# Tidying the four-layer hybrid kernel: unused arena carve, parameters and a local removed, long lines wrapped

A Trainium2 kernel in raw Bass, reviewed for correctness before it was run.

## The reference

~~~python
import jax, jax.numpy as jnp
from jax import lax
import numpy as np
D_MODEL = 1024
BATCH = 1
SEQ = 512
DEPTH = 4
N_MIXERS = 3
N_A_LAYERS = (DEPTH + 2) // 3
N_B_LAYERS = (DEPTH + 1) // 3
N_C_LAYERS = DEPTH // 3
NORM_EPS = 1e-6
NEG_BIG = -1e30
LB_FLOOR = 1e-30
A_WIDTH = D_MODEL
A_HEAD_DIM = 128
A_HEADS = A_WIDTH // A_HEAD_DIM
A_CHUNK = 64
B_HEAD_DIM = 64
B_HEADS = D_MODEL // B_HEAD_DIM
B_WIDTH = B_HEADS * B_HEAD_DIM
DILATED_GROUPS = ((128, 1), (512, 4), (2048, 16))
B_N_GROUPS = len(DILATED_GROUPS)
ALIBI_MAX_EXP = 8.0
C_WIDTH = D_MODEL
C_CHUNK = 128
C_GROUPS = 8
C_GROUP_DIM = C_WIDTH // C_GROUPS
kernel_name = 'hybrid_hgrn2_dilated_gmlp'
def rms_norm(x, w):
    xf = x.astype(jnp.float32)
    y = xf * lax.rsqrt(jnp.mean(xf * xf, axis=-1, keepdims=True) + NORM_EPS)
    return (y * w.astype(jnp.float32)).astype(x.dtype)
def layer_norm(x, w, b):
    xf = x.astype(jnp.float32)
    mu = jnp.mean(xf, axis=-1, keepdims=True)
    xc = xf - mu
    y = xc * lax.rsqrt(jnp.mean(xc * xc, axis=-1, keepdims=True) + NORM_EPS)
    return (y * w.astype(jnp.float32) + b.astype(jnp.float32)).astype(x.dtype)
def hgrn2_mixer(h, w_in, lower_bound, o_norm_w, w_out):
    bsz, seq, _ = h.shape
    n_chunks = seq // A_CHUNK
    q, f, inp_v, g = jnp.split(h @ w_in, 4, axis=-1)
    f32 = jnp.float32
    q = jax.nn.silu(q.astype(f32))
    f = f.astype(f32)
    lb = lower_bound.astype(f32)
    k = (1.0 - lb) * jax.nn.sigmoid(-f)
    log_f = jnp.logaddexp(jnp.log(jnp.maximum(lb, LB_FLOOR)),
                          jnp.log1p(-lb) + jax.nn.log_sigmoid(f))
    def heads(t):
        return t.reshape(bsz, n_chunks, A_CHUNK, A_HEADS, A_HEAD_DIM).transpose(1, 0, 3, 2, 4)
    xs = (heads(q), heads(k), heads(inp_v.astype(f32)), heads(log_f))
    causal = jnp.tril(jnp.ones((A_CHUNK, A_CHUNK), dtype=bool))
    def chunk_step(state, inp):
        qc, kc, vc, lc = inp
        b = jnp.cumsum(lc, axis=-2)
        diff = b[..., :, None, :] - b[..., None, :, :]
        decay = jnp.exp(jnp.where(causal[:, :, None], diff, NEG_BIG))
        scores = jnp.einsum('bhtk,bhsk,bhtsk->bhts', qc, kc, decay)
        o = scores @ vc + jnp.einsum('bhtk,bhkv->bhtv', qc * jnp.exp(b), state)
        b_last = b[..., -1:, :]
        state = (jnp.exp(b_last[..., 0, :])[..., None] * state
                 + jnp.einsum('bhsk,bhsv->bhkv', kc * jnp.exp(b_last - b), vc))
        return state, o
    state0 = jnp.zeros((bsz, A_HEADS, A_HEAD_DIM, A_HEAD_DIM), f32)
    _, o = lax.scan(chunk_step, state0, xs)
    o = o.transpose(1, 0, 3, 2, 4).reshape(bsz, seq, A_HEADS, A_HEAD_DIM)
    o = rms_norm(o, o_norm_w).reshape(bsz, seq, A_WIDTH)
    y = (o * jax.nn.silu(g.astype(f32))).astype(h.dtype)
    return y @ w_out
def dilated_window_attention(q, k, v, window, dilation, slopes):
    bsz, nh, seq, hd = q.shape
    n_keys = window // dilation
    sub_len = seq // dilation
    n_blk = -(-sub_len // n_keys)
    pad = n_blk * n_keys - sub_len
    def to_blocks(t):
        t = t.reshape(bsz, nh, sub_len, dilation, hd).transpose(0, 1, 3, 2, 4)
        t = jnp.pad(t, ((0, 0), (0, 0), (0, 0), (0, pad), (0, 0)))
        return t.reshape(bsz, nh, dilation, n_blk, n_keys, hd)
    def with_prev(t):
        prev = jnp.pad(t, ((0, 0), (0, 0), (0, 0), (1, 0), (0, 0), (0, 0)))[:, :, :, :-1]
        return jnp.concatenate([prev, t], axis=-2)
    qb = to_blocks(q)
    kb = with_prev(to_blocks(k))
    vb = with_prev(to_blocks(v))
    scores = jnp.einsum('bhrnid,bhrnjd->bhrnij', qb, kb).astype(jnp.float32) * (hd ** -0.5)
    qi = jnp.arange(n_keys)[:, None]
    kj = jnp.arange(2 * n_keys)[None, :]
    dist = n_keys + qi - kj
    key_idx = (jnp.arange(n_blk)[:, None, None] - 1) * n_keys + kj
    valid = (dist >= 0) & (dist <= n_keys) & (key_idx >= 0)
    alibi = -slopes.astype(jnp.float32)[:, None, None, None, None] * (dist * dilation).astype(jnp.float32)
    scores = jnp.where(valid, scores + alibi, NEG_BIG)
    lse = jax.nn.logsumexp(scores, axis=-1)
    p = jnp.exp(scores - lse[..., None])
    o = jnp.einsum('bhrnij,bhrnjd->bhrnid', p.astype(v.dtype), vb)
    o = o.reshape(bsz, nh, dilation, n_blk * n_keys, hd)[:, :, :, :sub_len]
    o = o.transpose(0, 1, 3, 2, 4).reshape(bsz, nh, seq, hd)
    lse = lse.reshape(bsz, nh, dilation, n_blk * n_keys)[..., :sub_len]
    lse = lse.transpose(0, 1, 3, 2).reshape(bsz, nh, seq)
    return o, lse
def dilated_attention_mixer(h, w_in, q_norm_w, k_norm_w, w_out):
    bsz, seq, _ = h.shape
    proj = h @ w_in
    n_qkv = 3 * B_N_GROUPS * B_WIDTH
    qkv = proj[..., :n_qkv].reshape(bsz, seq, B_N_GROUPS, 3, B_HEADS, B_HEAD_DIM)
    g = proj[..., n_qkv:]
    n_total = B_N_GROUPS * B_HEADS
    slopes = jnp.exp2(-ALIBI_MAX_EXP * jnp.arange(1, n_total + 1, dtype=jnp.float32) / n_total)
    slopes = slopes.reshape(B_N_GROUPS, B_HEADS)
    outs, lses = [], []
    for gi, (window, dilation) in enumerate(DILATED_GROUPS):
        q = rms_norm(qkv[:, :, gi, 0], q_norm_w[gi]).transpose(0, 2, 1, 3)
        k = rms_norm(qkv[:, :, gi, 1], k_norm_w[gi]).transpose(0, 2, 1, 3)
        v = qkv[:, :, gi, 2].transpose(0, 2, 1, 3)
        o, lse = dilated_window_attention(q, k, v, window, dilation, slopes[gi])
        outs.append(o)
        lses.append(lse)
    weights = jax.nn.softmax(jnp.stack(lses), axis=0)
    o = jnp.einsum('gbhs,gbhsd->bshd', weights.astype(outs[0].dtype), jnp.stack(outs))
    o = o.reshape(bsz, seq, B_WIDTH)
    y = (o.astype(jnp.float32) * jax.nn.silu(g.astype(jnp.float32))).astype(h.dtype)
    return y @ w_out
def spatial_gating_mixer(h, w_in, v_norm_w, v_norm_b, w_s, b_s, w_out):
    bsz, seq, _ = h.shape
    u, v, g = jnp.split(h @ w_in, 3, axis=-1)
    u = jax.nn.gelu(u)
    v = layer_norm(jax.nn.gelu(v), v_norm_w, v_norm_b)
    v = v.reshape(bsz, seq // C_CHUNK, C_CHUNK, C_GROUPS, C_GROUP_DIM)
    w_causal = w_s * jnp.tril(jnp.ones((C_CHUNK, C_CHUNK), dtype=w_s.dtype))
    s = jnp.einsum('gts,bnsgc->bntgc', w_causal, v) + b_s.T[None, None, :, :, None]
    y = u * s.reshape(bsz, seq, C_WIDTH) * jax.nn.silu(g)
    return y @ w_out
def setup_inputs(seed: int = 0) -> dict:
    key = jax.random.key(seed)
    ks = jax.random.split(key, 16)
    nrm = jax.random.normal
    f32 = jnp.float32
    return {
        'x': nrm(ks[0], (BATCH, SEQ, D_MODEL), f32),
        'norm_w': 1.0 + 0.02 * nrm(ks[1], (DEPTH, D_MODEL), f32),
        'a_w_in': nrm(ks[2], (N_A_LAYERS, D_MODEL, 4 * A_WIDTH), f32) * D_MODEL ** -0.5,
        'a_lower_bounds': 0.1 * nrm(ks[3], (N_A_LAYERS, A_WIDTH), f32),
        'a_o_norm_w': 1.0 + 0.02 * nrm(ks[4], (N_A_LAYERS, A_HEAD_DIM), f32),
        'a_w_out': nrm(ks[5], (N_A_LAYERS, A_WIDTH, D_MODEL), f32) * A_WIDTH ** -0.5,
        'b_w_in': nrm(ks[6], (N_B_LAYERS, D_MODEL, (3 * B_N_GROUPS + 1) * B_WIDTH), f32) * D_MODEL ** -0.5,
        'b_q_norm_w': 1.0 + 0.02 * nrm(ks[7], (N_B_LAYERS, B_N_GROUPS, B_HEAD_DIM), f32),
        'b_k_norm_w': 1.0 + 0.02 * nrm(ks[8], (N_B_LAYERS, B_N_GROUPS, B_HEAD_DIM), f32),
        'b_w_out': nrm(ks[9], (N_B_LAYERS, B_WIDTH, D_MODEL), f32) * B_WIDTH ** -0.5,
        'c_w_in': nrm(ks[10], (N_C_LAYERS, D_MODEL, 3 * C_WIDTH), f32) * D_MODEL ** -0.5,
        'c_v_norm_w': 1.0 + 0.02 * nrm(ks[11], (N_C_LAYERS, C_WIDTH), f32),
        'c_v_norm_b': 0.02 * nrm(ks[12], (N_C_LAYERS, C_WIDTH), f32),
        'c_w_s': nrm(ks[13], (N_C_LAYERS, C_GROUPS, C_CHUNK, C_CHUNK), f32) * C_CHUNK ** -0.5,
        'c_b_s': 1.0 + 0.1 * nrm(ks[14], (N_C_LAYERS, C_GROUPS, C_CHUNK), f32),
        'c_w_out': nrm(ks[15], (N_C_LAYERS, C_WIDTH, D_MODEL), f32) * C_WIDTH ** -0.5,
    }
def reference(x, norm_w, a_w_in, a_lower_bounds, a_o_norm_w, a_w_out,
              b_w_in, b_q_norm_w, b_k_norm_w, b_w_out,
              c_w_in, c_v_norm_w, c_v_norm_b, c_w_s, c_b_s, c_w_out):
    lb_soft = jax.nn.softmax(a_lower_bounds.astype(jnp.float32), axis=0)
    lower_bounds = jnp.cumsum(lb_soft, axis=0) - lb_soft[0]
    for layer in range(DEPTH):
        h = rms_norm(x, norm_w[layer])
        kind, idx = layer % N_MIXERS, layer // N_MIXERS
        if kind == 0:
            y = hgrn2_mixer(h, a_w_in[idx], lower_bounds[idx], a_o_norm_w[idx], a_w_out[idx])
        elif kind == 1:
            y = dilated_attention_mixer(h, b_w_in[idx], b_q_norm_w[idx], b_k_norm_w[idx], b_w_out[idx])
        else:
            y = spatial_gating_mixer(h, c_w_in[idx], c_v_norm_w[idx], c_v_norm_b[idx],
                                     c_w_s[idx], c_b_s[idx], c_w_out[idx])
        x = x + y.astype(x.dtype)
    return x
_drawn_inputs = setup_inputs
def setup_inputs(seed=0):
    import zlib
    import numpy as np
    out = dict(_drawn_inputs(seed))
    spreads = {}
    factors = {'a_lower_bounds': 8.0,
     'a_o_norm_w': 3.845,
     'b_q_norm_w': 8.0,
     'b_k_norm_w': 8.0,
     'c_v_norm_w': 8.0,
     'c_v_norm_b': 8.0}
    for name, (base, spread) in spreads.items():
        noise = np.random.default_rng([zlib.crc32(name.encode()), seed]).standard_normal(out[name].shape)
        drawn = base * np.exp(spread * noise) if base else spread * noise
        out[name] = __import__('jax').numpy.asarray(drawn.astype(out[name].dtype))
    for name, factor in factors.items():
        out[name] = (out[name] * factor).astype(out[name].dtype)
    return out
~~~

## The kernel before

This version passed the check below.

Parts that the change does not touch are left out, as marked.

~~~python
from contextlib import ExitStack
import numpy as np
import concourse.bass as bass
from concourse import mybir
F32 = mybir.dt.float32
F32R = mybir.dt.float32r
U8 = mybir.dt.uint8
ALU = mybir.AluOpType
ACT = mybir.ActivationFunctionType
AX = mybir.AxisListType.X
P = 128
D = 1024
S = 512
KT = D // P
TT = S // P
HEADS = D // P
EPS = 1e-6
LB_FLOOR = 1e-30
RAW = 4
HALF = 3
SLOTS = 2 * HALF + 1
A_PARTS = (1, 0, 2, 3)
B_PARTS = (0, 1, 2, 9, 3, 4, 5, 6, 7, 8)
A_CHUNKS, B_CHUNKS, OUT_CHUNKS = len(A_PARTS), len(B_PARTS), 8
OUT_RING = (0, 1, 3, 4, 2, 5, 6, 4)
OUT_COLUMNS = (0, 1, 2, 3, 4, 5, 7, 6)
WIDE = 4
NARROW = ((0, 0), (0, 1), (1, 0), (1, 1), (0, 2), (1, 2), (0, 3), (1, 3))
OUT_UNITS = WIDE + len(NARROW)
FINAL = tuple(WIDE + 1 + NARROW.index((1, t)) for t in range(4))
C_V_CHUNKS, C_UG_CHUNKS = 8, 16
LEVELS = 7
G_STEPS = LEVELS + 3
SMALL_CONSTANTS = 8
GELU_SCALE = 2 * (2 / np.pi) ** 0.5
MASKED = -3e38
DIL = (1, 4, 16)
WINDOW = (128, 512, 2048)
B_UNITS = 12
B_STEPS = 8
QK_TURNS = (8, 9, 11, 12, 14, 15)
SLOT, SLOT_STEP = 17, 9
LAYER_IN = (HEADS * A_CHUNKS, HEADS * B_CHUNKS, C_V_CHUNKS + C_UG_CHUNKS, HEADS * A_CHUNKS)
IN0 = [sum(LAYER_IN[:n]) + OUT_CHUNKS * n for n in range(4)]
OUT0 = [IN0[n] + LAYER_IN[n] for n in range(4)]
ACC_OF = (HEADS * A_CHUNKS, HEADS * (B_UNITS + 1), 4 * TT + C_UG_CHUNKS, HEADS * A_CHUNKS)
# ... lines 47 to 58 left out
def pair_ring(c):
    return c // 2 % 2 * HALF + c % 2
def c_ring(c):
    last = C_V_CHUNKS + C_UG_CHUNKS - 2
    return pair_ring(c) if c < last else (2, 5)[c - last]
def shape_constants():
# ... lines 65 to 70 left out
    masks[:, :P * TT] = np.tile(np.eye(P, dtype=np.float32), (1, TT))
    for n in range(LEVELS):
# ... lines 73 to 77 left out
        masks[:, at:at + 64 * TT] = np.tile(own.astype(np.float32), (1, TT))
# ... lines 79 to 87 left out
    slopes = np.tile(np.exp2(-8.0 * n / 48).astype(np.float32), (P, 1))
# ... lines 89 to 91 left out
def build(nc, x, norm_w, a_w_in, a_lower_bounds, a_o_norm_w, a_w_out, b_w_in, b_q_norm_w, b_k_norm_w,
# ... lines 93 to 95 left out
    def sb(name, shape, dt=F32):
        return ctx.enter_context(nc.sbuf_tensor(name, shape, dt))
    def sem(name):
        return ctx.enter_context(nc.semaphore(name))
    with ctx:
# ... lines 101 to 130 left out
        a_v, at = carve(at, 2, S)
        a_gate, at = carve(at, 2, S)
        a_sig, at = carve(at, 3, S)
        a_vt, at = carve(at, TT, P)
        a_sd, at = carve(at, TT, P)
# ... lines 136 to 145 left out
        b_raw, at = carve(at, B_UNITS, 256)
        b_qk, at = carve(at, 6, S)
        b_v, at = carve(at, 2, B_UNITS, P)
        b_gate, at = carve(at, 2, S)
        b_eg, at = carve(at, S)
        b_sq, at = carve(at, 256)
        b_s, at = carve(at, 2, 768)
        b_pt, at = carve(at, 2, 768)
        b_dist, at = carve(at, TT * S + 256)
        b_o, at = carve(at, TT, P)
        b_ss, at = carve(at, B_UNITS * 4)
        b_rs, at = carve(at, B_UNITS * 4)
        b_small, at = carve(at, 4, 2)
        slope = sb("slope", [P, 48])
        at = 0
        c_v, at = carve(at, TT, D)
        c_vw, at = carve(at, D)
        c_vb, at = carve(at, D)
        c_ws, at = carve(at, HEADS, P)
        c_wt, at = carve(at, HEADS, P)
        c_bs, at = carve(at, HEADS, P)
        c_sp, at = carve(at, S)
        c_x2, at = carve(at, 2, S)
        c_z, at = carve(at, 2, S)
        c_u, at = carve(at, 2, S)
        c_g, at = carve(at, 2, S)
        c_st, at = carve(at, TT, 12)
        c_mv, at = carve(at, TT, 4)
        causal, at = carve(at, P)
        ps = [ctx.enter_context(nc.psum_tensor(f"ps{n}", [P, S], F32)) for n in range(8)]
        acc = ps[0:2]
        score = ps[2:4]
        turn = ps[4:6]
        obank = ps[6]
        spare = ps[7]
        s_ident = sem("s_ident")
        s_const = sem("s_const")
        s_mask = sem("s_mask")
        s_dist = sem("s_dist")
        s_x = [sem(f"s_x{t}") for t in range(TT)]
        s_normw = sem("s_normw")
        raw_landed = [sem(f"raw_landed{n}") for n in range(RAW)]
        hi_done = sem("hi_done")
        lo_done = sem("lo_done")
# ... lines 190 to 204 left out
        out_ready = sem("out_ready")
        y_done = sem("y_done")
        y_hi = sem("y_hi")
        y_lo = sem("y_lo")
# ... lines 209 to 276 left out
        block = ctx.enter_context(nc.Block())
        def landed(n0, per, j, par, c):
            n = n0 + per * par + c
            return n % RAW, 16 * (n // RAW + 1) + 16 * (2 * per // RAW) * j
        def chunk(n0, per, j, par, c):
            return n0 + per * par + c + 2 * per * j
        def columns(w, col):
# ... lines 284 to 320 left out
        def _(sp):
            def load(slot, src, n):
                if static(n):
                    if n >= RAW:
                        sp.wait_ge(lo_done, n - (RAW - 1))
                    sp.dma_start(raw[:, slot], src).then_inc(raw_landed[slot], 16)
                else:
                    split = sp.to_reg(n - (RAW - 1))
                    sp.dma_start(raw[:, slot], src).wait_op(lo_done, split, "sem-ge").then_inc(raw_landed[slot], 16)
            def load_columns(n0, w, cols):
                for c, col in enumerate(cols):
                    load((n0 + c) % RAW, columns(w, col), n0 + c)
# ... lines 333 to 346 left out
            for n in range(layers):
# ... lines 348 to 353 left out
                if n == 1:
                    sp.wait_ge(y_done, KT)
                    sp.dma_start(b_dist, c_negdist).then_inc(s_dist, 16)
                    load_layer(n, b_w_in[0], B_PARTS)
                if n == 2:
                    sp.wait_ge(y_done, 2 * KT)
                    sp.dma_start(causal, c_causal).then_inc(s_cvec, 16)
                    sp.dma_start(c_ws, c_w_s[0].rearrange("g t s -> t g s")).then_inc(s_cvec, 16)
# ... lines 362 to 373 left out
        def _(pool):
# ... lines 375 to 382 left out
            pool.dma_start(slope[:], c_slopes).then_inc(s_const, 16)
            def split_lo(slot, ring, n):
                pool.wait_ge(hi_done, n + 1)
                nc.gpsimd.tensor_tensor(w_lo[:, ring], raw[:, slot], w_hi[:, ring].bitcast(F32),
# ... lines 387 to 404 left out
        def _(pe):
            def feature_step(bank, ring, k, tokens=slice(0, S)):
                w = (w_hi[:, ring, k, :], w_lo[:, ring, k, :])
                h = (op_hi[:, k, tokens], op_lo[:, k, tokens])
# ... lines 409 to 454 left out
            def lead_in(n):
# ... lines 456 to 468 left out
                if n == 0:
                    pe.wait_ge(h_lo, 6)
                    pe.wait_ge(s_const, 16 * SMALL_CONSTANTS)
                    nc.tensor.transpose(spare[:, 0:24], vec_rows[:], ident[0:24, 0:24]).then_inc(s_vecT, 1)
                if n != 2:
                    pe.wait_ge(h_lo, 8 * n + 8)
# ... lines 475 to 487 left out
            def layer_a(n, idx):
                H0 = HEADS * idx
                def body(j, par, proj, mix, end):
# ... lines 491 to 546 left out
                    def turn_o():
                        pe.wait_ge(on_done, h)
                        if not static(i) or i > 2:
                            pe.wait_ge(y_done, i + (KT * n - 2))
                        for t in range(TT):
                            last = nc.tensor.transpose(turn[1][:, t * P:(t + 1) * P], a_on[:, t], ident[:])
                        last.then_inc(oT_ready, 1)
                    def bank_free(c):
# ... lines 555 to 557 left out
                        if c == 1 and not first:
                            pe.wait_ge(gate_done, i + H0)
                        if c == 2:
                            pe.wait_ge(f_act, i + (H0 + 1))
# ... lines 562 to 579 left out
                    for ks in range(len(A_PARTS) * KT):
                        c, k = divmod(ks, KT)
                        if proj and static(i) and i == 0 and c < 2:
                            last = feature_step(acc[c][:, 256:S], a_ring(par, c), k, slice(256, S))
                            if k == KT - 1:
                                last.then_inc(acc_ready, 1)
                        elif proj:
                            if k == 0:
                                pe.wait_ge(lo_done, chunk(IN0[n], len(A_PARTS), j, par, c) + 1)
                                bank_free(c)
                            last = feature_step(acc[c % 2][:], a_ring(par, c), k)
                            if k == KT - 1:
                                last.then_inc(acc_ready, 1)
# ... lines 593 to 595 left out
            def layer_b(n):
                def body(j, par, proj, mix, end):
                    i = j * 2 + par
                    h = i - 1
                    prev = 1 - par
                    later = not static(h) or h > 0
                    def turn_qk(b):
                        g, part = divmod(b, 2)
                        pe.wait_ge(qn_done, h * 3 + (g + 1))
                        if b >= 2:
                            pe.wait_ge(qkT_done, h * 6 + (b - 1))
                        elif later:
                            pe.wait_ge(y_done, h + KT * n)
                        for t in range(TT):
                            last = nc.tensor.transpose(turn[b % 2][:, t * P:(t + 1) * P],
                                                       b_raw[:, g * 4 + t, part * P:(part + 1) * P], ident[:])
                        last.then_inc(qkT_ready, 1)
                    def scores(a):
                        e, t = divmod(a, TT)
                        head, tile = slice(e * 64, e * 64 + 64), slice(t * P, (t + 1) * P)
                        if a == 0:
                            pe.wait_ge(qkT_done, h * 6 + 6)
                        if a or later:
                            pe.wait_ge(s_biased, h * 8 + a)
                        nc.tensor.matmul(score[0][:], b_qk[head, 0, tile], b_qk[head, 1, :], start=True, stop=True)
                        nc.tensor.matmul(score[1][:, 0:P], b_qk[head, 2, tile], b_qk[head, 3, tile], start=True, stop=True)
                        nc.tensor.matmul(score[1][:, P:2 * P], b_qk[head, 4, tile], b_qk[head, 5, tile],
                                         start=True, stop=True).then_inc(s_ready, 1)
                    def turn_p(a):
                        pe.wait_ge(e_done, h * 8 + (a + 1))
                        if a:
                            pe.wait_ge(pT_act, h * 8 + a)
                            pe.wait_ge(pT_dve, h * 8 + a)
                        for c in range(6):
                            last = nc.tensor.transpose(turn[c // 4][:, c % 4 * P:(c % 4 + 1) * P],
                                                       b_s[:, a % 2, c * P:(c + 1) * P], ident[:])
                        last.then_inc(pT_ready, 1)
                    def values(a):
                        e, t = divmod(a, TT)
                        pe.wait_ge(pT_act, h * 8 + (a + 1))
                        pe.wait_ge(pT_dve, h * 8 + (a + 1))
                        if a >= 2 or later:
                            pe.wait_ge(bo_done, h * 8 + (a - 1))
                        for c in range(6):
                            unit = c if c < 4 else (c - 3) * TT + t
                            last = nc.tensor.matmul((obank, spare)[a % 2][:, 0:64], b_pt[:, a % 2, c * P:(c + 1) * P],
                                                    b_v[:, prev, unit, e * 64:(e + 1) * 64],
                                                    start=(c == 0), stop=(c == 5))
                        last.then_inc(bo_ready, 1)
                    def turn_o():
                        pe.wait_ge(bo_done, h * 8 + 8)
                        for t in range(TT):
                            last = nc.tensor.transpose(turn[0][:, t * P:(t + 1) * P], b_o[:, t], ident[:])
                        last.then_inc(boT_ready, 1)
                    def bank_free(v):
# ... lines 651 to 701 left out
            def layer_c(n):
# ... lines 703 to 708 left out
                def spatial(g):
                    pe.wait_ge(ln_done, TT)
                    pe.wait_ge(cwT_done, 1)
                    if g >= 4:
                        pe.wait_ge(y_done, KT * n + g - 3)
                    for t in range(TT):
                        tile = ps[2 + g % 4][:, t * P:(t + 1) * P]
                        last = nc.tensor.matmul(tile, c_v[:, t, g * P:(g + 1) * P], c_wt[:, g], start=True, stop=True)
                    last.then_inc(sp_ready, 1)
                for p in range(LAYER_IN[n] // 2):
# ... lines 719 to 725 left out
                    for c in range(2):
# ... lines 727 to 733 left out
                        for k in range(KT):
                            last = feature_step(acc[c][:], c_ring(2 * p + c), k)
                        last.then_inc(acc_ready, 1)
                    if p >= 7:
                        spatial(p - 7)
                for g in range(5, HEADS):
                    spatial(g)
                for k in range(KT - 1):
                    wide(n, k, (0, 1))
                for k in range(KT - 1):
                    wide(n, k, (2, 3))
            for t in range(2):
                transpose_x(0, t)
            for n in range(layers):
                lead_in(n)
                if n % 3 == 0:
                    layer_a(n, n // 3)
                elif n == 1:
                    layer_b(n)
                else:
                    layer_c(n)
                output_projection(n)
        @block.scalar
        def _(act):
            def split_hi(slot, landed_at, ring, n):
                act.wait_ge(raw_landed[slot], landed_at)
                nc.scalar.activation(w_hi[:, ring], raw[:, slot], ACT.Copy).then_inc(hi_done, 1)
            def split_chunks(n0, per, j, par, chunks, ring):
                for c in chunks:
                    slot, at = landed(n0, per, j, par, c)
                    split_hi(slot, at, ring(par, c), None)
            def split_pair(n0, p):
                for c in (2 * p, 2 * p + 1):
                    split_hi((n0 + c) % RAW, 16 * ((n0 + c) // RAW + 1), c_ring(c), None)
            def split_out(n, chunks):
                for c in chunks:
                    at = OUT0[n] + c
                    split_hi(at % RAW, 16 * (at // RAW + 1), OUT_RING[c], None)
            def split_first(n, chunks):
                for c in chunks:
                    at = IN0[n] + c
                    split_hi(at % RAW, 16 * (at // RAW + 1), c, None)
            def square(n, t):
                if n == 0:
                    act.wait_ge(s_x[t], 16)
                else:
                    act.wait_ge(x_new, OUT_UNITS * (n - 1) + FINAL[t])
                if TT * n + t >= 2:
                    act.wait_ge(xT_done, 8 * n + 2 * t - 2)
                nc.scalar.activation(xn[:, t % 2], xt[:, t], ACT.Square,
                                     accum_out=stat[:, t:t + 1]).then_inc(ssq_done, 1)
                act.wait_ge(ssq_done, TT * n + t + 1)
                nc.scalar.activation(stat[:, 4 + t:5 + t], stat[:, t:t + 1], ACT.Sqrt, scale=1.0 / D,
                                     bias=eps[:]).then_inc(root_done, 1)
            def norm(n):
                early = n != 1
                for t in range(TT):
                    square(n, t)
                    if n == 0 and t == 2:
                        split_first(0, (0, 1))
# ... lines 794 to 807 left out
            def split_y(n, k):
                act.wait_ge(y_done, KT * n + k + 1)
                nc.scalar.activation(op_hi[:, k], y[:, k], ACT.Copy).then_inc(y_hi, 1)
            def output_chunks(n):
# ... lines 812 to 815 left out
            def layer_a(n, idx):
                H0, A0, per = HEADS * idx, ACC0[n], len(A_PARTS)
                def body(j, par, proj, mix, end):
# ... lines 819 to 821 left out
                    if mix:
                        act.wait_ge(acc_ready, i * 4 + A0)
                        if not static(h) or h > 0:
                            act.wait_ge(gate_done, h)
                        nc.scalar.activation(a_sig[:, 1], acc[1][:], ACT.Sigmoid).then_inc(g_act, 1)
                        act.wait_ge(vT_ready, h + 1)
                        if later:
# ... lines 829 to 837 left out
                    if proj:
# ... lines 839 to 847 left out
                        if not (static(i) and i + H0 == 0):
                            act.wait_ge(kf_done, i + H0)
                        nc.scalar.activation(a_t[:, par, 0:S], acc[0][:], ACT.Sigmoid)
                        nc.scalar.activation(a_sig[:, 2], acc[0][:], ACT.Sigmoid, scale=-1.0).then_inc(f_act, 1)
                        act.wait_ge(acc_ready, i * 4 + (A0 + 2))
                        if not (static(i) and i + H0 == 0):
                            act.wait_ge(q_done, i + H0)
                        nc.scalar.activation(a_sig[:, 0], acc[1][:], ACT.Sigmoid).then_inc(q_act, 1)
                        split_chunks(IN0[n], per, j if par == 0 else j + 1, 1 - par, (0, 1), a_ring)
                        act.wait_ge(qk_done, i + (H0 + 1))
# ... lines 858 to 869 left out
                    if proj:
                        act.wait_ge(acc_ready, i * 4 + (A0 + 3))
                        if not (static(i) and i < 2):
                            act.wait_ge(vT_ready, i + (H0 - 1))
                        nc.scalar.activation(a_v[:, par], acc[0][:], ACT.Copy).then_inc(v_act, 1)
                    if mix:
                        act.wait_ge(o_ready, h + 1)
# ... lines 877 to 886 left out
            def layer_b(n):
                B0, per = ACC0[n], len(B_PARTS)
                def body(j, par, proj, mix, end):
# ... lines 890 to 893 left out
                    def qk_out(b):
# ... lines 895 to 898 left out
                        col = 18 + 3 * part + g
                        nc.scalar.activation(b_qk[:, b], turn[b % 2][:], ACT.Copy,
                                             scale=vec[:, col:col + 1]).then_inc(qkT_done, 1)
                    def exps(a):
# ... lines 903 to 912 left out
                    def unit(v):
                        u = b_unit(v)
                        bank = acc[(par + v) % 2]
                        act.wait_ge(acc_ready, i * 13 + (B0 + v + 1))
                        if not (static(i) and i == 0 and u == 0):
                            act.wait_ge(u_dve, i * 12 + u)
                        nc.scalar.activation(b_sq, bank[:, 0:256], ACT.Square)
                        if u == 0 and not (static(i) and i < 2):
                            act.wait_ge(bo_ready, i * 8 - 8)
                        nc.scalar.activation(b_v[:, par, u], bank[:, 256:384], ACT.Copy).then_inc(u_act, 1)
                    def gate():
                        act.wait_ge(acc_ready, i * 13 + (B0 + 5))
                        if not (static(i) and i == 0):
                            act.wait_ge(bgate_done, i)
                        nc.scalar.activation(b_eg, acc[par][:], ACT.Exp, scale=-1.0).then_inc(eg_done, 1)
                    def roots():
                        act.wait_ge(u_dve, i * 12 + 12)
                        if not (static(i) and i == 0):
                            act.wait_ge(qn_done, i * 3)
                        nc.scalar.activation(b_rs, b_ss, ACT.Sqrt, scale=1.0 / 64, bias=eps[:]).then_inc(broot_done, 1)
                    def chunks(cs, sem_, value):
                        if value is not None:
                            act.wait_ge(sem_, value)
                        split_chunks(IN0[n], per, j, par, cs, b_ring)
                    def next_group0():
                        act.wait_ge(acc_ready, i * 13 + (B0 + 9))
                        if static(i) and i == HEADS - 1:
                            split_out(n, (0, 1))
                        else:
                            split_chunks(IN0[n], per, j if par == 0 else j + 1, 1 - par, (0, 1, 2), b_ring)
                    plan = []
                    if proj:
                        first = static(i) and i == 0
                        if first:
                            plan.append((1, lambda: chunks((3, 4, 5, 6), out_ready, OUT_UNITS)))
                        else:
                            plan.append((1, lambda: chunks((3, 4, 5), acc_ready, i * 13 + B0)))
                            plan.append((SLOT + 6.5, lambda: chunks((6,), acc_ready, i * 13 + B0)))
                        plan.append((33, lambda: chunks((7, 8, 9), acc_ready, i * 13 + (B0 + 4))))
                        plan.append((73, next_group0))
                        for v in range(B_UNITS + 1):
# ... lines 954 to 961 left out
                    if mix and not proj:
                        plan.append((1, lambda: act.wait_ge(acc_ready, B0 + ACC_OF[n])))
                        plan.append((1.1, lambda: split_out(n, (2, 3))))
                        for k in range(KT - 1):
# ... lines 966 to 971 left out
            def layer_c(n):
                C0 = ACC0[n]
                def weights_out():
                    act.wait_ge(cwT_ready, 1)
# ... lines 976 to 986 left out
                for p in range(LAYER_IN[n] // 2):
# ... lines 988 to 1015 left out
                    if g >= 1:
                        act.wait_ge(cgate_done, g)
                    nc.scalar.activation(c_g[:, 0], acc[1][:], ACT.Sigmoid).then_inc(cg_act, 1)
                for k in range(4):
                    split_y(n, k)
# ... lines 1021 to 1040 left out
        def _(dve):
# ... lines 1042 to 1086 left out
            def bounds():
# ... lines 1088 to 1096 left out
                b = [bound[:, c, l] for c in range(5) for l in range(2)]
                nc.vector.tensor_scalar(vec[:, 18:21], vec[:, 18:21], 64 ** -0.5, None, ALU.mult)
                nc.vector.tensor_tensor(b[8], l0, l1, ALU.max).then_inc(vec_step, 1)
                dve.wait_ge(vec_step, 2)
# ... lines 1101 to 1109 left out
                step(nc.vector.tensor_tensor(b[5], b[5], b[6], ALU.subtract))
                nc.vector.tensor_scalar(bound[:, 0], bound[:, 2], LB_FLOOR, None, ALU.max)
                step(nc.vector.tensor_scalar(bound[:, 1], bound[:, 2], -1.0, 1.0, ALU.mult, ALU.add))
            def layer_a(n, idx):
                H0 = HEADS * idx
                if n == 0:
                    dve.wait_ge(s_mask, 16)
                    nc.vector.tensor_copy(a_mask[:], mask_f)
                nc.vector.memset(a_sq[:, 0], 1.0)
                nc.vector.memset(a_sd, 0.0).then_inc(sd_zero, 1)
                dve.wait_ge(sd_zero, idx + 1)
                nc.vector.tensor_copy(ones_sq, a_sq[:, 0])
                def body(j, par, proj, mix, end):
                    i = j * 2 + par
                    h = i + (H0 - 1)
                    prev = 1 - par
                    later = not static(h) or h > H0
                    def gate():
                        dve.wait_ge(g_act, h + 1)
                        nc.vector.tensor_tensor(a_gate[:, prev], acc[1][:], a_sig[:, 1], ALU.mult).then_inc(gate_done, 1)
                    def forget():
                        dve.wait_ge(f_act, i + (H0 + 1))
                        one_minus, floor = bound[:, 1, idx, bass.ds(i, 1)], bound[:, 0, idx, bass.ds(i, 1)]
                        nc.vector.tensor_scalar(a_t[:, par, 0:S], a_t[:, par, 0:S], one_minus, floor, ALU.mult, ALU.add)
                        nc.vector.tensor_scalar(a_k[:, par], a_sig[:, 2], one_minus, None, ALU.mult).then_inc(kf_done, 1)
                        dve.wait_ge(kf_done, i + (H0 + 1))
                    def decays(which):
                        for s in which:
                            size = S >> s
                            at = 2 * S - 2 * size
                            pairs = a_t[:, par, at:at + size].rearrange("p (b u) -> p b u", u=2)
                            nc.vector.tensor_tensor(a_t[:, par, at + size:at + size + size // 2],
                                                    pairs[:, :, 0], pairs[:, :, 1], ALU.mult).then_inc(t_step, 1)
                            dve.wait_ge(t_step, i * LEVELS + (LEVELS * H0 + s + 1))
                    def query():
                        dve.wait_ge(q_act, i + (H0 + 1))
                        nc.vector.tensor_tensor(a_q[:, par], acc[1][:], a_sig[:, 0], ALU.mult).then_inc(q_done, 1)
                    def products():
                        q, k = a_q[:, par], a_k[:, par]
                        dve.wait_ge(q_done, i + (H0 + 1))
                        if not (static(i) and i + H0 == 0):
                            dve.wait_ge(qk_lo_done, i + H0)
                        nc.vector.tensor_tensor(a_qk[:, 0:S], q, k, ALU.mult)
                        nc.vector.tensor_tensor(q, q, a_t[:, par, 0:S], ALU.mult).then_inc(qf_done, 1)
                    def pair_products():
                        q, k = a_q[:, par], a_k[:, par]
                        dve.wait_ge(qf_done, i + (H0 + 1))
                        nc.vector.tensor_tensor(a_qk[:, S:], q.rearrange("p (b u) -> p b u", u=2)[:, :, 1],
# ... lines 1158 to 1200 left out
                    def into_y():
                        dve.wait_ge(oT_ready, h)
                        nc.vector.scalar_tensor_tensor(y[:, i - 2], turn[1][:], vec[:, 16 + idx:17 + idx],
                                                       a_gate[:, par], ALU.mult, ALU.mult).then_inc(y_done, 1)
                    for g in range(8):
                        if mix:
# ... lines 1207 to 1215 left out
                        if g == 6 and proj:
                            query()
                        if g == 7 and proj:
                            products()
                        if g >= 4 and proj:
                            decays({4: (0,), 5: (1, 2), 6: (3, 4), 7: (5, 6)}[g])
                    if mix:
                        taken(8)
                        move_on(8)
                    if mix and not proj:
                        split_y(n, 6)
                    if proj:
                        pair_products()
                        split_products()
                    if mix:
                        o_norm()
                iterations(dve, body)
            def layer_b(n):
                B0 = ACC0[n]
                dve.wait_ge(s_dist, 16)
                def body(j, par, proj, mix, end):
                    i = j * 2 + par
                    h = i - 1
                    prev = 1 - par
                    later = not static(h) or h > 0
                    def unit(v):
                        u = b_unit(v)
                        bank = acc[(par + v) % 2]
                        dve.wait_ge(u_act, i * 12 + (u + 1))
                        if mix and u % 4 == 0:
                            dve.wait_ge(qkT_ready, h * 6 + (2 * (u // 4) + 2))
                        nc.vector.tensor_copy(b_raw[:, u], bank[:, 0:256])
                        if u == 0 and not (static(i) and i == 0):
                            dve.wait_ge(broot_done, i)
                        nc.vector.tensor_reduce(b_ss[:, u * 4:u * 4 + 4], b_sq.rearrange("p (c d) -> p c d", c=4),
                                                AX, ALU.add).then_inc(u_dve, 1)
                    def gate():
                        dve.wait_ge(eg_done, i + 1)
                        nc.vector.tensor_scalar(b_eg, b_eg, 1.0, None, ALU.add).then_inc(bg_step, 1)
                        dve.wait_ge(bg_step, i * 2 + 1)
                        nc.vector.reciprocal(b_eg, b_eg).then_inc(bg_step, 1)
                        dve.wait_ge(bg_step, i * 2 + 2)
                        nc.vector.tensor_tensor(b_gate[:, par], acc[par][:], b_eg, ALU.mult).then_inc(bgate_done, 1)
                    def norm_qk():
                        dve.wait_ge(broot_done, h + 1)
# ... lines 1261 to 1266 left out
                    def bias(a):
                        e, t = divmod(a, TT)
                        dve.wait_ge(s_ready, h * 8 + (a + 1))
                        if a >= 2 or later:
                            dve.wait_ge(pT_ready, h * 8 + (a - 1))
                        parts = ((slice(0, S), b_dist[:, t * S:(t + 1) * S], score[0][:]),
                                 (slice(S, S + P), b_dist[:, TT * S:TT * S + P], score[1][:, 0:P]),
                                 (slice(S + P, S + 2 * P), b_dist[:, TT * S + P:], score[1][:, P:2 * P]))
                        for g, (to, dist, of) in enumerate(parts):
                            last = nc.vector.scalar_tensor_tensor(b_s[:, a % 2, to], dist,
# ... lines 1277 to 1280 left out
                        nc.vector.tensor_reduce(b_small[:, 0, a % 2:a % 2 + 1], b_s[:, a % 2], AX, ALU.max,
                                                negate=True).then_inc(m_done, 1)
                    def p_out(a):
                        dve.wait_ge(pT_ready, h * 8 + (a + 1))
                        if a >= 2 or later:
                            dve.wait_ge(bo_ready, h * 8 + (a - 1))
                        nc.vector.tensor_copy(b_pt[:, a % 2, S:], turn[1][:, 0:256]).then_inc(pT_dve, 1)
                    def o_out(a):
                        e, t = divmod(a, TT)
                        dve.wait_ge(e_done, h * 8 + (a + 1))
                        nc.vector.reciprocal(b_small[:, 2, a % 2:a % 2 + 1],
                                             b_small[:, 1, a % 2:a % 2 + 1]).then_inc(l_done, 1)
                        dve.wait_ge(l_done, h * 8 + (a + 1))
                        dve.wait_ge(bo_ready, h * 8 + (a + 1))
                        if a == 0 and later:
                            dve.wait_ge(boT_ready, h)
                        nc.vector.tensor_scalar(b_o[:, t, e * 64:(e + 1) * 64], (obank, spare)[a % 2][:, 0:64],
                                                b_small[:, 2, a % 2:a % 2 + 1], None, ALU.mult).then_inc(bo_done, 1)
                    def into_y():
                        dve.wait_ge(boT_ready, h + 1)
                        split = "p (r q a) -> p r q a"
                        nc.vector.tensor_tensor(y[:, h].rearrange("p (a q r) -> p r q a", q=4, r=4),
                                                turn[0][:].rearrange(split, r=4, q=4),
                                                b_gate[:, prev].rearrange(split, r=4, q=4), ALU.mult).then_inc(y_done, 1)
                    plan = []
                    if proj:
                        for v in range(B_UNITS + 1):
                            plan.append((8 * v + 8.5, gate if v == 4 else lambda v=v: unit(v)))
                    if mix:
                        plan.append((0, norm_qk))
                        for a in range(B_STEPS):
                            plan.append((SLOT + SLOT_STEP * a + 0.5, lambda a=a: bias(a)))
                            plan.append((SLOT + SLOT_STEP * a + 10.4, lambda a=a: p_out(a)))
                            plan.append((SLOT + SLOT_STEP * a + 19, lambda a=a: o_out(a)))
                        plan.append((103.5, into_y))
                    if mix and not proj:
                        for k in range(KT - 1):
                            plan.append((SLOT + SLOT_STEP * k + 0.6, lambda k=k: split_y(n, k)))
                    for _, step in sorted(plan, key=lambda p: p[0]):
                        step()
                iterations(dve, body)
            def layer_c(n):
# ... lines 1323 to 1355 left out
                def gated(g):
                    dve.wait_ge(sp_ready, g + 1)
                    if g:
                        dve.wait_ge(y_done, KT * n + g)
                    nc.vector.tensor_tensor(c_sp.rearrange("p (t c) -> p t c", t=TT),
                                            ps[2 + g % 4][:].rearrange("p (t c) -> p t c", t=TT),
                                            c_bs[:, g].unsqueeze(1).to_broadcast([P, TT, P]),
                                            ALU.add).then_inc(sp_done, 1)
                    dve.wait_ge(sp_done, g + 1)
                    nc.vector.tensor_tensor(y[:, g], y[:, g], c_sp, ALU.mult).then_inc(y_done, 1)
                for u in range(16):
                    p, t = divmod(u, TT)
# ... lines 1368 to 1370 left out
                for g in range(HEADS):
                    layer_norm({1: (0,), 2: (1, 2), 3: (3,)}.get(g, ()))
                    gelu(16 + g, acc[0][:], S, y[:, g])
                    dve.wait_ge(cg_act, g + 1)
                    nc.vector.tensor_tensor(c_g[:, 1], c_g[:, 0], acc[1][:], ALU.mult).then_inc(cgate_done, 1)
                    dve.wait_ge(cgate_done, g + 1)
                    nc.vector.tensor_tensor(y[:, g], y[:, g], c_g[:, 1], ALU.mult).then_inc(cug_done, 1)
# ... lines 1378 to 1400 left out
_INPUTS = ("x", "norm_w", "a_w_in", "a_lower_bounds", "a_o_norm_w", "a_w_out", "b_w_in", "b_q_norm_w",
           "b_k_norm_w", "b_w_out", "c_w_in", "c_v_norm_w", "c_v_norm_b", "c_w_s", "c_b_s", "c_w_out")
def kernel(**inputs):
# ... lines 1404 to 1408 left out
    args = [nc.dram_tensor(name, a.shape, mybir.dt.from_np(a.dtype), kind="ExternalInput").ap()
            for name, a in arrays.items()]
    result = nc.dram_tensor("out_0", (1, S, D), F32, kind="ExternalOutput").ap()
# ... lines 1412 to 1415 left out
~~~

## The change

The edit clears leftovers from the kernel without altering what any engine computes. It drops the `c_u` scratch buffer from the layer C arena, the unused last parameter of `split_hi`, the optional wait in `chunks`, and the local `B0` in the vector engine's `layer_b`. Several long calls are wrapped onto two lines. The instruction streams should stay the same, with the layer C buffers after `c_z` simply packed 1024 columns lower.

~~~diff
--- before.py
+++ after.py
@@ -166,9 +166,8 @@
         c_bs, at = carve(at, HEADS, P)
         c_sp, at = carve(at, S)
         c_x2, at = carve(at, 2, S)
         c_z, at = carve(at, 2, S)
-        c_u, at = carve(at, 2, S)
         c_g, at = carve(at, 2, S)
         c_st, at = carve(at, TT, 12)
         c_mv, at = carve(at, TT, 4)
         causal, at = carve(at, P)
@@ -617,9 +616,10 @@
                             pe.wait_ge(qkT_done, h * 6 + 6)
                         if a or later:
                             pe.wait_ge(s_biased, h * 8 + a)
                         nc.tensor.matmul(score[0][:], b_qk[head, 0, tile], b_qk[head, 1, :], start=True, stop=True)
-                        nc.tensor.matmul(score[1][:, 0:P], b_qk[head, 2, tile], b_qk[head, 3, tile], start=True, stop=True)
+                        nc.tensor.matmul(score[1][:, 0:P], b_qk[head, 2, tile], b_qk[head, 3, tile],
+                                         start=True, stop=True)
                         nc.tensor.matmul(score[1][:, P:2 * P], b_qk[head, 4, tile], b_qk[head, 5, tile],
                                          start=True, stop=True).then_inc(s_ready, 1)
                     def turn_p(a):
                         pe.wait_ge(e_done, h * 8 + (a + 1))
@@ -754,26 +754,26 @@
                     layer_c(n)
                 output_projection(n)
         @block.scalar
         def _(act):
-            def split_hi(slot, landed_at, ring, n):
+            def split_hi(slot, landed_at, ring):
                 act.wait_ge(raw_landed[slot], landed_at)
                 nc.scalar.activation(w_hi[:, ring], raw[:, slot], ACT.Copy).then_inc(hi_done, 1)
             def split_chunks(n0, per, j, par, chunks, ring):
                 for c in chunks:
                     slot, at = landed(n0, per, j, par, c)
-                    split_hi(slot, at, ring(par, c), None)
+                    split_hi(slot, at, ring(par, c))
             def split_pair(n0, p):
                 for c in (2 * p, 2 * p + 1):
-                    split_hi((n0 + c) % RAW, 16 * ((n0 + c) // RAW + 1), c_ring(c), None)
+                    split_hi((n0 + c) % RAW, 16 * ((n0 + c) // RAW + 1), c_ring(c))
             def split_out(n, chunks):
                 for c in chunks:
                     at = OUT0[n] + c
-                    split_hi(at % RAW, 16 * (at // RAW + 1), OUT_RING[c], None)
+                    split_hi(at % RAW, 16 * (at // RAW + 1), OUT_RING[c])
             def split_first(n, chunks):
                 for c in chunks:
                     at = IN0[n] + c
-                    split_hi(at % RAW, 16 * (at // RAW + 1), c, None)
+                    split_hi(at % RAW, 16 * (at // RAW + 1), c)
             def square(n, t):
                 if n == 0:
                     act.wait_ge(s_x[t], 16)
                 else:
@@ -929,11 +929,10 @@
                         act.wait_ge(u_dve, i * 12 + 12)
                         if not (static(i) and i == 0):
                             act.wait_ge(qn_done, i * 3)
                         nc.scalar.activation(b_rs, b_ss, ACT.Sqrt, scale=1.0 / 64, bias=eps[:]).then_inc(broot_done, 1)
-                    def chunks(cs, sem_, value):
-                        if value is not None:
-                            act.wait_ge(sem_, value)
+                    def chunks(cs, used, value):
+                        act.wait_ge(used, value)
                         split_chunks(IN0[n], per, j, par, cs, b_ring)
                     def next_group0():
                         act.wait_ge(acc_ready, i * 13 + (B0 + 9))
                         if static(i) and i == HEADS - 1:
@@ -1125,14 +1124,16 @@
                     prev = 1 - par
                     later = not static(h) or h > H0
                     def gate():
                         dve.wait_ge(g_act, h + 1)
-                        nc.vector.tensor_tensor(a_gate[:, prev], acc[1][:], a_sig[:, 1], ALU.mult).then_inc(gate_done, 1)
+                        nc.vector.tensor_tensor(a_gate[:, prev], acc[1][:], a_sig[:, 1],
+                                                ALU.mult).then_inc(gate_done, 1)
                     def forget():
                         dve.wait_ge(f_act, i + (H0 + 1))
                         one_minus, floor = bound[:, 1, idx, bass.ds(i, 1)], bound[:, 0, idx, bass.ds(i, 1)]
                         nc.vector.tensor_scalar(a_t[:, par, 0:S], a_t[:, par, 0:S], one_minus, floor, ALU.mult, ALU.add)
-                        nc.vector.tensor_scalar(a_k[:, par], a_sig[:, 2], one_minus, None, ALU.mult).then_inc(kf_done, 1)
+                        nc.vector.tensor_scalar(a_k[:, par], a_sig[:, 2], one_minus, None,
+                                                ALU.mult).then_inc(kf_done, 1)
                         dve.wait_ge(kf_done, i + (H0 + 1))
                     def decays(which):
                         for s in which:
                             size = S >> s
@@ -1230,9 +1231,8 @@
                     if mix:
                         o_norm()
                 iterations(dve, body)
             def layer_b(n):
-                B0 = ACC0[n]
                 dve.wait_ge(s_dist, 16)
                 def body(j, par, proj, mix, end):
                     i = j * 2 + par
                     h = i - 1
@@ -1300,9 +1300,10 @@
                         dve.wait_ge(boT_ready, h + 1)
                         split = "p (r q a) -> p r q a"
                         nc.vector.tensor_tensor(y[:, h].rearrange("p (a q r) -> p r q a", q=4, r=4),
                                                 turn[0][:].rearrange(split, r=4, q=4),
-                                                b_gate[:, prev].rearrange(split, r=4, q=4), ALU.mult).then_inc(y_done, 1)
+                                                b_gate[:, prev].rearrange(split, r=4, q=4),
+                                                ALU.mult).then_inc(y_done, 1)
                     plan = []
                     if proj:
                         for v in range(B_UNITS + 1):
                             plan.append((8 * v + 8.5, gate if v == 4 else lambda v=v: unit(v)))
~~~

## The check

The check is the build for the chip, then a run in the instruction-level simulator with its race detector on. The run must end, and the outputs must be finite and agree with the reference within bounds. The ways it can end:

A. it passes
B. a data race: two accesses to the same memory (SBUF, PSUM or DRAM) that nothing orders, a PSUM bank conflict among them
C. a semaphore race: a wait that different increments can meet, or an increment or clear that is not ordered with a wait and can change what the wait sees
D. deadlock or hang: instructions wait on each other for ever, whether the build finds the cycle, the simulator stops, or the run times out
E. NaN or inf turns up in an output or on the way
F. wrong values: finite, but they differ from the reference by more than the check allows
G. a read of memory that was never written or still holds another tile's data, or an access out of bounds
H. the build refuses the kernel: no space, an operand or instruction that the hardware rules do not allow, or a check of the builder such as low-precision accumulation
I. the chip stops the program with an error

## The review, before the run

**Arena shift (the only change to addresses).** Removing `c_u, at = carve(at, 2, S)` moves `c_g`, `c_st`, `c_mv` and `causal` down by 1024 words.
- Counting from `at = 0`, `c_z` ends at 11776.
- `c_g` moves from 12800–13824 to 11776–12800.
- `c_st` now starts at 12800, `c_mv` at 12848, and `causal` occupies 12864–12992 instead of 13888–14016.
- The top of layer C falls, so space cannot run out. The shift is whole fp32 words, so alignment holds, and start partitions are unchanged.

**Layer B to C.** If the layer B carve also starts at 0, which its hidden start line does not show, `b_s` is 11008–12544 and `b_pt` is 12544–14080.
- `causal` stays inside `b_pt`, moving from the `a % 2 == 1` half to the other. `c_g` now covers the end of `b_s` and the first 256 words of `b_pt`.
- The DMA into `causal` is behind `sp.wait_ge(y_done, 2 * KT)`. Layers A and B each add 8 to `y_done`, so 16 means the last `into_y` of layer B has finished.
- `b_pt` is read by PE in `values`, which increments `bo_ready`. DVE's `o_out` waits for that and increments `bo_done`. PE's `turn_o` waits for `h * 8 + 8` and increments `boT_ready`, and `into_y` waits for that. Both halves of `b_pt` are finished by then.
- `b_s` is read by `turn_p`, which runs before `values` on the same chain.
- `c_g` is written by ACT only late in layer C, and `c_st` and `c_mv` belong to its layer norm. These follow layer C projections, whose input depends on layer B's output projection and so on all eight `y` tiles.

**Layer C to the second layer A.** The first arena writes there are `memset(a_sq[:, 0], 1.0)` and `memset(a_sd, 0.0)` on DVE.
- They follow DVE's layer C work in program order and stand behind DVE's wait on `y_hi` in `split_y`, which ACT raises only after its own wait for the last `y_done`.
- `c_g[:, 0]` is written by ACT and read by DVE behind `dve.wait_ge(cg_act, g + 1)`. `c_g[:, 1]` is written and read on DVE around `cgate_done`.
- ACT writes need layer 3 projections, which depend on `x_new` and hence on every `y` of layer C.
- `a_mask[:]` is addressed like a separately allocated tensor, unlike the carved views, so data kept from layer 0 to layer 3 should not be in the moved range.

**Is `c_u` still used?** No visible line names it. The u branch writes straight to `y` with `gelu(16 + g, acc[0][:], S, y[:, g])`, then multiplies by `c_g[:, 1]`, so the buffer has no remaining role. The hidden parts of `layer_c` are the residual risk, and a leftover use would be a NameError at build.

**`split_hi`.** All four visible wrappers (`split_chunks`, `split_pair`, `split_out`, `split_first`) now pass three arguments. The body never used `n`. `hi_done` still rises once per chunk in the same order, so the lo split and SP loads see the same counts.

**`chunks`.** The visible calls pass `(out_ready, OUT_UNITS)`, `(acc_ready, i * 13 + B0)` twice, and `(acc_ready, i * 13 + (B0 + 4))`. None passes None, so the unconditional wait emits the same instruction. ACT keeps its own `B0`.

**DVE `B0`.** The visible vector steps count by `u_act`, `eg_done`, `broot_done`, `s_ready`, `e_done` and similar semaphores. None needs the accumulator base. The hidden lines of `norm_qk` and `bias` are short and continue those same chains.

**Wrapped lines.** `score[1]` keeps `start=True, stop=True`. `gate_done`, `kf_done` and `y_done` keep their increments on the same instructions.

**PSUM and numerics.** Bank use, flags, dtypes and arithmetic are unchanged. `causal` is still fully loaded by the same DMA, and `c_g` is written before it is read.

The place that deserves the least trust is the removed `c_u` carve, because it moves four live buffers and depends on hidden layer C code not naming it. The ordering above does not depend on the exact offset.

A 95%, B 1%, C 0.3%, D 0.4%, E 0.3%, F 0.7%, G 0.3%, H 1.9%, I 0.1%.

Forecast: A.

## The result

The version passed the check.

## Which parts matter

Each of these was run through the same check:

- the change without its part at lines 1129 to 1134 (from `nc.vector.tensor_tensor(a_gate[:, prev], acc[1][:], a_sig[:, 1], ALU.m`) of the kernel before: passed the check

## Why

The edit holds because only one part reaches the hardware, the removed `c_u` carve. That part moves four layer C buffers into space whose earlier users have finished.

**The shift.** Counting from `at = 0`, `c_z` ends at 11776.
- `c_g` moves from 12800–13824 to 11776–12800.
- `c_st` and `c_mv` follow, up to 12864.
- `causal` is at 12864–12992 instead of 13888–14016.

Taking layer B's carve as starting at 0 (that line is left out), `b_s` is 11008–12544 and `b_pt` is 12544–14080. `causal` therefore leaves the half of `b_pt` used by odd steps and enters the half used by even steps. `c_g` now lies over the second half of `b_s` and 256 words of `b_pt`.

**The `causal` load.** SP issues it after `sp.wait_ge(y_done, 2 * KT)`, that is 16. Layer A supplies 8 and layer B 8, so the wait opens only after layer B's last `into_y`, at `h` = 7. That step waits for `boT_ready`, which follows `pe.wait_ge(bo_done, h * 8 + 8)`. Each `bo_done` comes after `dve.wait_ge(bo_ready, h * 8 + (a + 1))`, and `bo_ready` is on the last matmul that reads `b_pt`. So all eight steps at `h` = 7 have finished reading both halves before the DMA starts. A wait of `KT` on `y_done` would not by itself have shown that layer B had finished with `b_pt`.

**`c_g`.** `turn_p` reads `b_s` on PE, ahead of `values` on the same chain. ACT writes `c_g[:, 0]` from a layer C projection bank, and that projection's input depends on all eight tiles of layer B's `y`. Within layer C, `act.wait_ge(cgate_done, g)` protects the next write and `dve.wait_ge(cg_act, g + 1)` the read.

**Python-only parts.**
- `split_hi` never used `n`, and all four printed callers now pass three arguments. A caller left with four would have been a TypeError at build.
- Every printed call of `chunks` passes a wait value that is not None, so the unconditional wait emits the same instruction.
- `c_u` and the vector engine's `B0` appear in no printed use. The engine functions run in Python while the kernel is built, so a leftover use of an unbound name on an executed path would have stopped the build. The pass shows there was none.

**Wrapped lines.** The increments stay on the same instructions. Had the wrap lost `.then_inc(kf_done, 1)`, DVE would have stopped at the next wait in `forget`, `dve.wait_ge(kf_done, i + (H0 + 1))`, because the only printed increment stands just before it. Losing `y_done` in layer B's `into_y` would have left SP's wait for 16 short.

**What the runs settle.** The whole change passed with the race detector on, so the new layout raised no race and changed no value beyond the bounds. The change without its part at lines 1129 to 1134 also passed, which fits those wraps doing nothing. The arena shift alone and each name removal alone were not run. Exact overlaps with layers A and B rest on start lines that are left out, so the pass supports the printed ordering without proving each overlap.

## On a chip

No chip run is shown. The Trainium skill's page "ScalarE: Activation LUTs" says Exp and Sqrt come from tables with error budgets of 400 and 65536 ULP; whether the simulator reproduces that error, and so how near the bounds a chip would land, is not shown.

## The review in hindsight

The forecast was right. The deciding step was treating the removed carve as an address change: it computed the new offsets, found which layer B buffers they cover, and followed `y_done` = 16 back through `boT_ready`, `bo_done` and `bo_ready` to the last reads of `b_pt`. Its closing remark that the ordering "does not depend on the exact offset" is why the hidden start of layer B's carve did not matter.

It also named a remaining risk, a leftover name that would stop the build, and gave H the largest chance after A.

The weakest step is the claim that `a_mask` is outside the arena, taken from its being written as `a_mask[:]`. That is a reading of style and not an allocation line; the review did hedge it with "addressed like". The pass is consistent with it but does not test it separately.

## What to carry to other kernels

When an edit removes one buffer from a hand-packed arena, recompute the offset of every buffer carved after it, and list which earlier or later phase uses those words. Then, for each engine or DMA queue that writes a moved buffer, find the wait before its first new write and follow it back to the last old reads and writes, and check the next phase's first writes against the last new reads in the same way. Where such a wait covers the whole earlier phase, the ordering against that phase does not rest on the exact offset. For removed names and parameters, check each printed caller, and for wrapped calls check that every `.then_inc` and flag is still on the same instruction.
